# Rescheduling the trunk phase of a hand-synchronised GLA/SGU/MoE kernel: gate-row sums, the last SGU mix, router preparation and the routing bias

A Trainium2 kernel in raw Bass, reviewed for correctness before it was run.

## The reference

~~~python
import jax, jax.numpy as jnp
from jax import lax
import numpy as np
D_MODEL = 1024
BATCH = 1
SEQ = 128
DEPTH = 1
DEC_BATCH = 1
DEC_SEQ = 512
PAST_LEN = 128
GRID_W = 64
D_MIX = D_MODEL
GLA_HEADS = 4
GLA_WIDTH = D_MIX // 2
GLA_DV = GLA_WIDTH // GLA_HEADS
GLA_DK = GLA_DV // 2
GLA_LOWRANK = 16
GLA_GATE_NORM = 16.0
GLA_CHUNK = 64
SGU_WIDTH = D_MIX - GLA_WIDTH
SGU_GROUPS = 4
SGU_CH = SGU_WIDTH // SGU_GROUPS
SGU_CHUNK = 128
N_EXPERTS = 16
EC_CAPACITY_FACTOR = 2
D_EXPERT = 2048
EPS = 1e-6
QK_W = GLA_HEADS * GLA_DK
OFF_Q = 0
OFF_K = OFF_Q + QK_W
OFF_V = OFF_K + QK_W
OFF_G = OFF_V + GLA_WIDTH
OFF_AF = OFF_G + GLA_WIDTH
OFF_AB = OFF_AF + GLA_LOWRANK
OFF_U = OFF_AB + GLA_LOWRANK
OFF_SV = OFF_U + SGU_WIDTH
D_IN = OFF_SV + SGU_WIDTH
kernel_name = "hybrid_gla_sgu_ecmoe_diffusion_step"
def rmsnorm(x, w):
    xf = x.astype(jnp.float32)
    y = xf * lax.rsqrt(jnp.mean(xf * xf, axis=-1, keepdims=True) + EPS)
    return (y * w.astype(jnp.float32)).astype(x.dtype)
def grid_sincos(n_tokens, dtype):
    rows = n_tokens // GRID_W
    r = jnp.broadcast_to(jnp.arange(rows, dtype=jnp.float32)[:, None], (rows, GRID_W)).reshape(-1)
    col = jnp.broadcast_to(jnp.arange(GRID_W, dtype=jnp.float32)[None, :], (rows, GRID_W)).reshape(-1)
    nf = D_MODEL // 4
    omega = 1.0 / (10000.0 ** (jnp.arange(nf, dtype=jnp.float32) / nf))
    def emb(p):
        a = p[:, None] * omega[None, :]
        return jnp.concatenate([jnp.sin(a), jnp.cos(a)], axis=-1)
    return jnp.concatenate([emb(r), emb(col)], axis=-1).astype(dtype)
def gla_chunked(q, k, v, log_a, s0):
    b, T, H, DK = q.shape
    DV = v.shape[-1]
    n = T // GLA_CHUNK
    f32 = jnp.float32
    q = q.astype(f32).reshape(b, n, GLA_CHUNK, H, DK)
    k = k.astype(f32).reshape(b, n, GLA_CHUNK, H, DK)
    v32 = v.astype(f32).reshape(b, n, GLA_CHUNK, H, DV)
    cum = jnp.cumsum(log_a.astype(f32).reshape(b, n, GLA_CHUNK, H, DK), axis=2)
    qe = q * jnp.exp(cum)
    ke = k * jnp.exp(-cum)
    mask = jnp.tril(jnp.ones((GLA_CHUNK, GLA_CHUNK), dtype=bool))
    att = jnp.einsum('bnihd,bnjhd->bnhij', qe, ke)
    att = jnp.where(mask[None, None, None], att, 0.0)
    o_intra = jnp.einsum('bnhij,bnjhe->bnihe', att, v32)
    last = cum[:, :, -1]
    kd = k * jnp.exp(last[:, :, None] - cum)
    ds = jnp.einsum('bnjhd,bnjhe->bnhde', kd, v32)
    def step(S, inp):
        dec, d = inp
        return dec[..., None] * S + d, S
    s_fin, s_starts = lax.scan(step, s0.astype(f32),
                               (jnp.moveaxis(jnp.exp(last), 1, 0), jnp.moveaxis(ds, 1, 0)))
    o_inter = jnp.einsum('bnihd,nbhde->bnihe', qe, s_starts)
    out = (o_intra + o_inter).reshape(b, T, H, DV)
    return out.astype(v.dtype), s_fin.astype(v.dtype)
def sgu_chunked(u_in, v_in, norm_w, ws, bs):
    b, T, _ = u_in.shape
    u = jax.nn.gelu(u_in)
    v = rmsnorm(jax.nn.gelu(v_in).reshape(b, T, SGU_GROUPS, SGU_CH), norm_w.reshape(SGU_GROUPS, SGU_CH))
    v = v.reshape(b, T // SGU_CHUNK, SGU_CHUNK, SGU_GROUPS, SGU_CH)
    vm = jnp.einsum('gpq,bnqgc->bnpgc', ws, v) + bs.T[None, None, :, :, None]
    return u * vm.reshape(b, T, SGU_WIDTH)
def ec_moe(x, router_w, w1, w3, w2):
    b, T, D = x.shape
    N = b * T
    xf = x.reshape(N, D)
    probs = jax.nn.softmax(jnp.matmul(xf.astype(jnp.float32), router_w.astype(jnp.float32)), axis=-1)
    cap = EC_CAPACITY_FACTOR * N // N_EXPERTS
    gates, idx = lax.top_k(probs.T, cap)
    xe = xf[idx]
    h = jax.nn.silu(jnp.einsum('ecd,edf->ecf', xe, w1)) * jnp.einsum('ecd,edf->ecf', xe, w3)
    ye = jnp.einsum('ecf,efd->ecd', h, w2) * gates[..., None].astype(x.dtype)
    out = jnp.zeros_like(xf).at[idx.reshape(-1)].add(ye.reshape(-1, D))
    return out.reshape(b, T, D)
def trunk_layer(x, mod, s0_f, s0_b, norm1_w, w_in, wa2_f, ba_f, wa2_b, ba_b, gla_norm_w,
                sgu_norm_w, sgu_ws, sgu_bs, w_out, norm2_w, router_w, w1, w3, w2):
    b, T, _ = x.shape
    shift1, scale1, gate1, shift2, scale2, gate2 = jnp.split(mod[:, None, :].astype(x.dtype), 6, axis=-1)
    h = rmsnorm(x, norm1_w) * (1.0 + scale1) + shift1
    p = jnp.matmul(h, w_in)
    q = p[..., OFF_Q:OFF_Q + QK_W].reshape(b, T, GLA_HEADS, GLA_DK) * (GLA_DK ** -0.5)
    k = p[..., OFF_K:OFF_K + QK_W].reshape(b, T, GLA_HEADS, GLA_DK)
    v = p[..., OFF_V:OFF_V + GLA_WIDTH].reshape(b, T, GLA_HEADS, GLA_DV)
    g = p[..., OFF_G:OFF_G + GLA_WIDTH]
    la_f = jax.nn.log_sigmoid((jnp.matmul(p[..., OFF_AF:OFF_AF + GLA_LOWRANK], wa2_f) + ba_f).astype(jnp.float32)) / GLA_GATE_NORM
    la_b = jax.nn.log_sigmoid((jnp.matmul(p[..., OFF_AB:OFF_AB + GLA_LOWRANK], wa2_b) + ba_b).astype(jnp.float32)) / GLA_GATE_NORM
    la_f = la_f.reshape(b, T, GLA_HEADS, GLA_DK)
    la_b = la_b.reshape(b, T, GLA_HEADS, GLA_DK)
    o_f, s_f = gla_chunked(q, k, v, la_f, s0_f)
    o_b, s_b = gla_chunked(jnp.flip(q, 1), jnp.flip(k, 1), jnp.flip(v, 1), jnp.flip(la_b, 1), s0_b)
    o = rmsnorm(o_f + jnp.flip(o_b, 1), gla_norm_w).reshape(b, T, GLA_WIDTH) * jax.nn.silu(g)
    s = sgu_chunked(p[..., OFF_U:OFF_U + SGU_WIDTH], p[..., OFF_SV:OFF_SV + SGU_WIDTH], sgu_norm_w, sgu_ws, sgu_bs)
    x = x + gate1 * jnp.matmul(jnp.concatenate([o, s], axis=-1), w_out)
    h2 = rmsnorm(x, norm2_w) * (1.0 + scale2) + shift2
    x = x + gate2 * ec_moe(h2, router_w, w1, w3, w2)
    return x, s_f, s_b
def setup_inputs(seed: int = 0) -> dict:
    key = jax.random.key(seed)
    ks = jax.random.split(key, 32)
    f32 = jnp.float32
    nrm = lambda i, shape, s: jax.random.normal(ks[i], shape, f32) * s
    st_shape = (DEC_BATCH, DEPTH, GLA_HEADS, GLA_DK, GLA_DV)
    return {
        "x_prompt": nrm(0, (BATCH, SEQ, D_MODEL), 1.0),
        "x_sample": nrm(1, (DEC_BATCH, DEC_SEQ, D_MODEL), 1.0),
        "state_gla_fwd": nrm(2, st_shape, 0.5),
        "state_gla_bwd": nrm(3, st_shape, 0.5),
        "c": nrm(4, (DEC_BATCH, D_MODEL), 1.0),
        "c_ctx": nrm(5, (D_MODEL,), 1.0),
        "ada_w": nrm(6, (DEPTH, D_MODEL, 6 * D_MODEL), 0.5 * D_MODEL ** -0.5),
        "ada_b": nrm(7, (DEPTH, 6 * D_MODEL), 0.02),
        "norm1_w": 1.0 + nrm(8, (DEPTH, D_MODEL), 0.02),
        "w_in": nrm(9, (DEPTH, D_MODEL, D_IN), D_MODEL ** -0.5),
        "gla_wa2_f": nrm(10, (DEPTH, GLA_LOWRANK, QK_W), GLA_LOWRANK ** -0.5),
        "gla_ba_f": nrm(11, (DEPTH, QK_W), 0.1),
        "gla_wa2_b": nrm(12, (DEPTH, GLA_LOWRANK, QK_W), GLA_LOWRANK ** -0.5),
        "gla_ba_b": nrm(13, (DEPTH, QK_W), 0.1),
        "gla_norm_w": 1.0 + nrm(14, (DEPTH, GLA_DV), 0.02),
        "sgu_norm_w": 1.0 + nrm(15, (DEPTH, SGU_WIDTH), 0.02),
        "sgu_ws": nrm(16, (DEPTH, SGU_GROUPS, SGU_CHUNK, SGU_CHUNK), SGU_CHUNK ** -0.5),
        "sgu_bs": 1.0 + nrm(17, (DEPTH, SGU_GROUPS, SGU_CHUNK), 0.02),
        "w_out": nrm(18, (DEPTH, D_MIX, D_MODEL), D_MIX ** -0.5),
        "norm2_w": 1.0 + nrm(19, (DEPTH, D_MODEL), 0.02),
        "router_w": nrm(20, (DEPTH, D_MODEL, N_EXPERTS), D_MODEL ** -0.5),
        "exp_w1": nrm(21, (DEPTH, N_EXPERTS, D_MODEL, D_EXPERT), D_MODEL ** -0.5),
        "exp_w3": nrm(22, (DEPTH, N_EXPERTS, D_MODEL, D_EXPERT), D_MODEL ** -0.5),
        "exp_w2": nrm(23, (DEPTH, N_EXPERTS, D_EXPERT, D_MODEL), D_EXPERT ** -0.5),
        "final_norm_w": 1.0 + nrm(24, (D_MODEL,), 0.02),
    }
def reference(x_prompt, x_sample, state_gla_fwd, state_gla_bwd, c, c_ctx, ada_w, ada_b, norm1_w, w_in,
              gla_wa2_f, gla_ba_f, gla_wa2_b, gla_ba_b, gla_norm_w, sgu_norm_w, sgu_ws, sgu_bs, w_out,
              norm2_w, router_w, exp_w1, exp_w3, exp_w2, final_norm_w):
    def layer_params(l):
        return (norm1_w[l], w_in[l], gla_wa2_f[l], gla_ba_f[l], gla_wa2_b[l], gla_ba_b[l], gla_norm_w[l],
                sgu_norm_w[l], sgu_ws[l], sgu_bs[l], w_out[l], norm2_w[l], router_w[l],
                exp_w1[l], exp_w3[l], exp_w2[l])
    xp = x_prompt
    zero_state = jnp.zeros((xp.shape[0], GLA_HEADS, GLA_DK, GLA_DV), xp.dtype)
    ctx_f, ctx_b = [], []
    for l in range(DEPTH):
        mod_ctx = (jnp.matmul(jax.nn.silu(c_ctx), ada_w[l]) + ada_b[l])[None, :]
        xp, s_f, s_b = trunk_layer(xp, mod_ctx, zero_state, zero_state, *layer_params(l))
        ctx_f.append(s_f)
        ctx_b.append(s_b)
    y_prompt = rmsnorm(xp, final_norm_w)
    new_state_gla_fwd = jnp.stack(ctx_f, axis=1)
    new_state_gla_bwd = jnp.stack(ctx_b, axis=1)
    xs = x_sample + grid_sincos(x_sample.shape[1], x_sample.dtype)[None]
    for l in range(DEPTH):
        mod = jnp.matmul(jax.nn.silu(c), ada_w[l]) + ada_b[l]
        xs, _, _ = trunk_layer(xs, mod, state_gla_fwd[:, l], state_gla_bwd[:, l], *layer_params(l))
    y_sample = rmsnorm(xs, final_norm_w)
    return (y_prompt, y_sample, new_state_gla_fwd, new_state_gla_bwd)
_drawn_inputs = setup_inputs
def setup_inputs(seed=0):
    import zlib
    import numpy as np
    out = dict(_drawn_inputs(seed))
    spreads = {}
    factors = {'state_gla_fwd': 8.0,
     'state_gla_bwd': 8.0,
     'gla_norm_w': 8.0,
     'sgu_norm_w': 8.0,
     'sgu_bs': 8.0,
     'norm2_w': 8.0,
     'final_norm_w': 2.873}
    for name, (base, spread) in spreads.items():
        noise = np.random.default_rng([zlib.crc32(name.encode()), seed]).standard_normal(out[name].shape)
        drawn = base * np.exp(spread * noise) if base else spread * noise
        out[name] = __import__('jax').numpy.asarray(drawn.astype(out[name].dtype))
    for name, factor in factors.items():
        out[name] = (out[name] * factor).astype(out[name].dtype)
    return out
~~~

## The kernel before

This version passed the check below.

Parts that the change does not touch are left out, as marked.

~~~python
from contextlib import ExitStack
import numpy as np
import concourse.bass as bass
from concourse import mybir
ALU = mybir.AluOpType
ACT = mybir.ActivationFunctionType
F32 = mybir.dt.float32
I32 = mybir.dt.int32
U32 = mybir.dt.uint32
AX_X = mybir.AxisListType.X
P = 128
D = 1024
KT = D // P
SAMPLE, PROMPT = 512, 128
TILES = (SAMPLE + PROMPT) // P
ST = SAMPLE // P
TOK = SAMPLE + PROMPT
HEADS, DK, DV = 4, 64, 128
CH = 64
CHUNKS = TOK // CH
SCH = SAMPLE // CH
LOWRANK = 16
GATE_NORM = 16.0
GROUPS = 4
EXPERTS = 16
FE = 2048
CAP_S, CAP_P = 2 * SAMPLE // EXPERTS, 2 * PROMPT // EXPERTS
SLOTS = CAP_S + CAP_P
GRID_W = 64
EPS = 1e-6
LAST = EXPERTS - 1
COL_QK, COL_V, COL_G, COL_A, COL_U, COL_SV = 0, 512, 1024, 1536, 1568, 2080
BANKS = 8
ADA_ORDER = list(range(12))
PAIRS = KT // 2
CHUNK_F = 4096
RING = 6
TRUNK_RING = 3
ZERO_PRODUCTS = 5
V_C, V_CCTX, V_ADAB, V_N1, V_BS, V_BA, V_GLAW, V_ROWS = 0, 8, 16, 64, 72, 76, 80, 81
C_ROWS = V_ADAB
GATE1, SHIFT2, SCALE2, GATE2 = 16, 24, 32, 40
def shift1(kt):
    return 4 * (kt // 2) + kt % 2
def shape_constants():
    j = np.arange(P)[:, None]
    i = np.arange(P)[None, :]
    same = (j // CH) == (i // CH)
    ident = np.eye(P, dtype=np.float32)
    fwd = (same & (j <= i)).astype(np.float32)
    bwd = (same & (j > i)).astype(np.float32)
    keep = np.broadcast_to((np.arange(TOK) % CH != 0).astype(np.float32), (P, TOK))
    table = np.concatenate([ident, fwd, bwd, keep], axis=1).astype(np.float32)
    nf = D // 4
    omega = (1.0 / (np.float32(10000.0) ** (np.arange(nf, dtype=np.float32) / np.float32(nf)))).astype(np.float32)
# ... lines 56 to 62 left out
FRONT = {("cvec",): 1, ("posC",): 4, ("posR", 0): 5, ("posR", 1): 6, ("posR", 2): 7, ("posR", 3): 0, ("vec",): 1, ("adaR", 0): 1,
# ... lines 64 to 66 left out
SUMMED = range(4, 10)
PLACED = {("out", ST, 0): 0, ("out", ST, 1): 1, ("pS",): 2, ("mT", ST, 0): 4, ("mT", ST, 1): 5, ("adaR", 10): 3, ("slotsS",): 7,
          ("adaT", 10): 6, ("adaR", 11): 3, ("g2", 0): 4, ("g2", 2): 5, ("adaT", 11): 6, ("g2", 1): 2, ("g2", 3): 3, ("XS", 0): 4, ("XS", 1): 7, ("hT", ST, 0): 5,
          ("hT", ST, 1): 6, ("lgT", ST): 4, ("logit", ST): 4, ("pP",): 7, ("slots",): 5, ("XP",): 6}
def job_numbers():
    names = list(FRONT)
    names += [("qkP",), ("wsT",)]
    names += [("aS",), ("aP",)] + [("zS", h) for h in range(HEADS)] + [("zP",)]
    names += [("v", t) for t in range(TILES)]
    names += [("g", t) for t in range(TILES)] + [("sum", 6)]
    names += [("kd", t) for t in range(TILES)] + [("sum", 7)] + [("ds", n) for n in range(CHUNKS)] + [("sum", 8)]
    names += [("u", 0)] + [("g1", qd) for qd in range(4)] + [("u", t) for t in range(1, TILES)]
    names += [(name, t) for t in range(2) for name in ("attF", "attB")]
    names += [("sv", 0), ("sum", 9), ("sv", 1), ("mix", 0), ("o", 0)] + [(name, t - i) for t in range(2, TILES) for i, name in enumerate(("sv", "mix"))]
    names += [("mix", ST), ("bias_two",), ("mT", 0, 0), ("mT", 0, 1), ("bias",)]
    for t in range(2, TILES + 1):
        if t < TILES:
            names += [("attF", t), ("attB", t)]
        names += [("o", t - 1)] + ([("logit", t - 4)] if t >= 4 else []) + [("out", t - 2, 0)]
        if t < TILES:
            names += [("mT", t - 1, 0), ("mT", t - 1, 1)]
        if t >= 3:
            names += [("hT", t - 3, 0), ("hT", t - 3, 1)]
        names += [("out", t - 2, 1)]
        if t >= 3:
            names += [("lgT", t - 3)]
    names += [("hT", ST - 1, 0), ("hT", ST - 1, 1), ("logit", ST - 2), ("lgT", ST - 1), ("logit", ST - 1), ("pS",), ("mT", ST, 0), ("mT", ST, 1), ("adaR", 10), ("out", ST, 0), ("out", ST, 1)]
    names += [("slotsS",), ("adaT", 10), ("adaR", 11), ("g2", 0), ("g2", 2), ("adaT", 11), ("g2", 1), ("g2", 3)]
    names += [("XS", 0), ("XS", 1), ("hT", ST, 0), ("hT", ST, 1), ("lgT", ST), ("logit", ST), ("pP",), ("slots",), ("XP",)]
# ... lines 96 to 103 left out
JOB, TRUNK_IN_BANK = job_numbers()
ROLES = [["R1_0"], ["R3_0"], ["R1_1"], ["R3_1"], ["R1_2"], ["R3_2"], ["Y_A"], ["Y_B"]]
ROLE_BANK = {role: b for b, roles in enumerate(ROLES) for role in roles}
# ... lines 107 to 109 left out
OUT_ORDER = [ST] + list(range(ST))
PART = 32
PADDED = 3 * PART
PARTS = 3
EXPERT_CHUNKS = [(which, k2) for k2 in range(KT // 2) for which in range(2)]
ADA = [("ada", 512 * c) for c in range(12)]
EXTRA = ("first", "second")
TRUNK_CHUNKS = [(ADA[0], 0), (ADA[1], 1), (("in", COL_QK), 2), (ADA[2], "first"), (ADA[3], "second"), (ADA[4], 0), (("in", COL_V), 1),
                (ADA[5], 2), (("in", COL_G), 0), (ADA[6], 1), (ADA[7], 2), (ADA[8], 1), (("in", COL_U), 0), (("in", COL_SV), 2), (ADA[9], 1),
                (("out", 0), 0), (("out", 512), 1), (ADA[10], 2), (ADA[11], 2)]
CHUNK_OF = {c: n for n, (c, slot) in enumerate(TRUNK_CHUNKS)}
CHUNK_SLOT = [slot for c, slot in TRUNK_CHUNKS]
# ... lines 122 to 126 left out
EXPERT_SLOT = [3, 4, 5, 0, 1, 2]
LOADS_BEFORE = [CHUNK_SLOT.count(s) for s in range(RING)]
EXPERT_LOADS = 12
def trunk_kernel(nc, x_prompt, x_sample, s0_f, s0_b, c, c_ctx, ada_w, ada_b, norm1_w, w_in, wa2_f, ba_f,
                 wa2_b, ba_b, gla_norm_w, sgu_norm_w, sgu_ws, sgu_bs, w_out, norm2_w, router_w, w1, w3, w2,
                 final_norm_w, table, pos_row, pos_col, y_prompt, y_sample, new_f, new_b):
    with ExitStack() as ctx:
        def sb(name, cols):
            return ctx.enter_context(nc.sbuf_tensor(name, [P, cols], F32))
        def sem(name):
            return ctx.enter_context(nc.semaphore(name))
# ... lines 138 to 243 left out
        psum = ctx.enter_context(nc.psum_tensor("psum", [P, BANKS, 512], F32))
        xn2_dram = nc.dram_tensor("xn2_dram", [TOK, D], F32, kind="Internal").ap()
        acc_dram = nc.dram_tensor("acc_dram", [TOK, D], F32, kind="Internal").ap()
# ... lines 247 to 419 left out
        def _(sp):
# ... lines 421 to 454 left out
            def load_expert_chunk(m, expert):
                slot = EXPERT_SLOT[m % RING]
                if m < 8:
                    which, k2 = EXPERT_CHUNKS[m]
                    src = (w1, w3)[which][0, bass.ds(expert, 1)].rearrange("a (p k) n -> p (a k) n", p=P)[:, 2 * k2:2 * k2 + 2, :]
                    dst = chunk(slot).rearrange("p (k n) -> p k n", k=2)
                else:
                    src = w2[0, bass.ds(expert, 1)].rearrange("a (p k) n -> p (a k) n", p=P)[:, (m - 8) * 4:(m - 8) * 4 + 4, :]
                    dst = chunk(slot).rearrange("p (k n) -> p k n", k=4)
                sp.dma_start(dst, src).then_inc(slot_loaded[slot], 16)
# ... lines 465 to 488 left out
                sp.dma_start(dst, y_out[:, t, :]).then_inc(y_saved, 16)
            sp.wait_ge(y_saved, 16 * TILES)
            sp.wait_ge(state_saved, 32)
            sp.wait_ge(last_saved, 32)
        @block.gpsimd
        def _(pool):
            nc.gpsimd.memset(zeros, 0.0).then_inc(zeros_ready, 1)
            nc.gpsimd.memset(silu_c, 0.0).then_inc(silu_c_zeroed, 1)
            nc.gpsimd.memset(a_up, 0.0).then_inc(wa_zeroed, 1)
            nc.gpsimd.memset(gate1_sums, 0.0).then_inc(gate1_zeroed, 1)
            pool.wait_ge(wa_zeroed, 1)
            pool.wait_ge(gate1_zeroed, 1)
            pool.wait_ge(mod_ready, PAIRS)
            for w in range(2):
                pool.dma_start(gate1_sums[0:1, w, :], ada_b[:, 128 * GATE1:128 * GATE1 + D]).then_inc(gate1_bias_loaded, 16)
            for gr in range(4):
                lo = gr * PART
                pool.dma_start(a_up[lo:lo + LOWRANK, :, 0:DK], wa2_f[0].rearrange("r (h n) -> r h n", n=DK)).then_inc(wa_loaded, 16)
                pool.dma_start(a_up[lo + LOWRANK:lo + 2 * LOWRANK, :, DK:P], wa2_b[0].rearrange("r (h n) -> r h n", n=DK))\
                    .then_inc(wa_loaded, 16)
            pool.dma_start(w_a, in_k[:, :, COL_A:COL_A + 2 * LOWRANK]).then_inc(wa_loaded, 16)
            pool.dma_start(router, router_w[0].rearrange("(p k) e -> p k e", k=KT)).then_inc(router_loaded, 16)
            for i, src in enumerate((norm2_w[0], ada_b[0, 128 * SHIFT2:128 * SHIFT2 + D], ada_b[0, 128 * SCALE2:128 * SCALE2 + D])):
                pool.dma_start(vecs2[:, i, :], src.rearrange("(p k) -> p k", k=KT)).then_inc(vecs2_loaded, 16)
            pool.dma_start(sgu_w, sgu_norm_w.to_broadcast([P, 512])).then_inc(sguw_loaded, 16)
            wait_filled(pool, JOB["adaR", 3])
            nc.gpsimd.memset(att, 0.0).then_inc(pool_zeroed, 1)
            pool.wait_ge(ident_loaded, 16)
            nc.gpsimd.tensor_scalar(twice_diag, ident, 1.0, None, ALU.add).then_inc(twice_diag_ready, 1)
            pool.wait_ge(twice_diag_ready, 1)
            def double_diagonal(t):
                wait_stored(pool, JOB["attF", t])
                wait_stored(pool, JOB["attB", t])
                nc.gpsimd.tensor_tensor(att[:, t % 2, :, :], att[:, t % 2, :, :], twice_diag[:, None, :].to_broadcast([P, HEADS, P]), ALU.mult)\
                    .then_inc(att_ready, 1)
            def save_rows(t):
# ... lines 525 to 539 left out
            wait_filled(pool, JOB["o", ST])
            nc.gpsimd.memset(xe[:, :, SLOTS:PADDED], 0.0).then_inc(xe_zeroed, 1)
            pool.wait_ge(xn2_saved, 16 * ST)
            wait_stored(pool, JOB["slotsS",])
            pool.indirect_dma_start(out=xe_rows[0:CAP_S, :], out_offset=None, in_=xn2_dram[0:SAMPLE, :],
                                    in_offset=bass.IndirectOffsetOnAxis(ap=slot_first_s[0:CAP_S, 0:1], axis=0)).then_inc(gathered, 16)
            save_rows(ST)
            pool.dma_start(final_w, final_norm_w.rearrange("(a n) -> a n", a=1).to_broadcast([P, D])).then_inc(final_loaded, 16)
            pool.wait_ge(xn2_saved, 16 * TILES)
            pool.wait_ge(slots_ready, 2)
# ... lines 550 to 576 left out
        def _(pe):
# ... lines 578 to 589 left out
            def ada_turn(c5):
# ... lines 591 to 595 left out
                filled(mm, n)
            def sum_rows(c5):
                pe.wait_ge(ada_step, 2 * KT * (c5 - 3))
                n = JOB["sum", c5]
# ... lines 600 to 696 left out
            for gr in range(GROUPS):
                mm = nc.tensor.transpose(bank(n)[:, gr * P:(gr + 1) * P], ws[:, gr, :], ident)
            filled(mm, n)
            pe.wait_ge(wa_loaded, 16 * 9)
# ... lines 701 to 718 left out
                mm = nc.tensor.matmul(bank(n)[:, hd * P:(hd + 1) * P], a_up[:, hd, :], aT[:, SAMPLE:TOK], start=True, stop=True)
            filled(mm, n)
            project("v", COL_V)
            project("g", COL_G)
            pe.wait_ge(ones_ready, 1)
            sum_rows(6)
            pe.wait_ge(kdT_ready, 1)
            kdT = rem.rearrange("p (h n) -> p h n", h=HEADS)
            for t in range(TILES):
                n = JOB["kd", t]
                wait_bank_free(pe, n)
                for hd in range(HEADS):
                    mm = nc.tensor.transpose(bank(n)[:, hd * P:(hd + 1) * P], kdT[:, hd, t * P:(t + 1) * P], ident)
                filled(mm, n)
            sum_rows(7)
            for t in range(TILES):
                jobs = (JOB["ds", 2 * t], JOB["ds", 2 * t + 1])
                wait_stored(pe, JOB["v", t])
                wait_stored(pe, JOB["kd", t])
                for n in jobs:
                    wait_bank_free(pe, n)
                for hd in range(HEADS):
                    for half, n in enumerate(jobs):
                        rows = slice(half * CH, (half + 1) * CH)
                        mm = nc.tensor.matmul(bank(n)[:, hd * P:(hd + 1) * P], kd[rows, t, hd, :],
                                              v[rows, t, hd * P:(hd + 1) * P], start=True, stop=True)
                        if hd == HEADS - 1:
                            filled(mm, n)
            def gate_rows(name, gate, quarters):
                for qd in quarters:
                    n = JOB[name, qd]
                    wait_bank_free(pe, n)
                    for j in range(4):
                        mm = nc.tensor.matmul(bank(n)[:, j * P:(j + 1) * P],
                                              mod[:, gate + 4 * (qd % 2) + j, qd // 2:qd // 2 + 1].to_broadcast([P, P]), ident,
                                              start=True, stop=True)
                    filled(mm, n)
# ... lines 756 to 765 left out
            def gla_out(t):
# ... lines 767 to 779 left out
                filled(mm, n)
            def mix_channels(t):
                n = JOB["mix", t]
                pe.wait_ge(sgu_vn_ready, t + 1)
                wait_bank_free(pe, n)
# ... lines 785 to 788 left out
            def gate1_products():
                pe.wait_ge(ada_step, 4 * KT)
                for w in range(2):
                    for half in range(2):
                        n = JOB["g1", 2 * w + half]
                        wait_bank_free(pe, n)
                        filled(nc.tensor.matmul(bank(n), ones.to_broadcast([P, P]), gate1_sums[:, w, half * 512:(half + 1) * 512],
                                                start=True, stop=True), n)
            sum_rows(8)
            project("u", COL_U, [0])
            gate1_products()
# ... lines 800 to 805 left out
            project("sv", COL_SV, [0])
            sum_rows(9)
            project("sv", COL_SV, [1])
            mix_channels(0)
            pe.wait_ge(fin_ready, 1)
            gla_out(0)
            for t in range(2, TILES):
                project("sv", COL_SV, [t])
                mix_channels(t - 1)
            mix_channels(ST)
            def spare_products(name, at, count):
                wait_bank_free(pe, JOB[name, at])
                for i in range(count):
                    nc.tensor.matmul(bank(JOB[name, at])[:, 0:3 * P], ident, consts[:, 0:3 * P], start=True, stop=True)
            def mix_turn(t):
                pe.wait_ge(o_ready, t + 1)
                pe.wait_ge(s_ready, t + 1)
                for half in range(2):
                    n = JOB["mT", t, half]
                    wait_bank_free(pe, n)
                    src = o_rows(t) if half == 0 else s[:, t, :]
                    for j in range(4):
                        mm = nc.tensor.transpose(bank(n)[:, j * P:(j + 1) * P], src[:, j * P:(j + 1) * P], ident)
                    filled(mm, n)
            def mix_out(t, half):
                wait_stored(pe, JOB["mT", t, 0])
                wait_stored(pe, JOB["mT", t, 1])
                w = wait_trunk_chunk(pe, CHUNK_OF["out", 512 * half])
                n = JOB["out", t, half]
# ... lines 835 to 840 left out
            def route_turn(t):
                pe.wait_ge(x1_ready, t + 1)
                for half in range(2):
                    n = JOB["hT", t, half]
                    wait_bank_free(pe, n)
                    for j in range(4):
                        kt = 4 * half + j
                        mm = nc.tensor.transpose(bank(n)[:, j * P:(j + 1) * P], by_row(x[:, t, :])[:, kt, :], ident)
                    filled(mm, n)
            def route_parts(t):
# ... lines 851 to 854 left out
                for i in range(2):
                    for gr in range(4):
                        kt = 4 * i + gr
                        mm = nc.tensor.matmul(bank(n)[gr * PART:(gr + 1) * PART, 0:P], router_amp[:, kt].rearrange("p w e -> p (w e)"), h2T[:, kt, :],
                                              start=(i == 0), stop=(i == 1))
                filled(mm, n)
            def route_sum(t):
# ... lines 862 to 864 left out
                wait_stored(pe, JOB["lgT", t])
                filled(nc.tensor.matmul(bank(n)[:, 0:EXPERTS], logit_parts, group_sum[:, w * EXPERTS:(w + 1) * EXPERTS], start=True, stop=True), n)
            def route_bias_sums():
                n = JOB["bias_two",]
                wait_bank_free(pe, n)
                for kt in range(KT):
                    mm = nc.tensor.matmul(bank(n)[0:2, 0:EXPERTS], mod[:, SHIFT2 + kt, 0:2], router[:, kt, :], start=(kt == 0), stop=(kt == KT - 1))
                filled(mm, n)
            def route_bias():
                wait_stored(pe, JOB["bias_two",])
                n = JOB["bias",]
                wait_bank_free(pe, n)
                for w in range(2):
                    mm = nc.tensor.matmul(bank(n)[:, w * EXPERTS:(w + 1) * EXPERTS], ident[0:2, w:w + 1].to_broadcast([2, P]), bias_two,
                                          start=True, stop=True)
                filled(mm, n)
            pe.wait_ge(mod_summed, 8)
            pe.wait_ge(router_loaded, 16)
            route_bias_sums()
            mix_turn(0)
            route_bias()
            for t in range(2, TILES + 1):
                if t < TILES:
                    attention(t)
                gla_out(t - 1)
                if t >= 4:
                    route_sum(t - 4)
                mix_out(t - 2, 0)
                if t < TILES:
                    mix_turn(t - 1)
                if t >= 3:
                    route_turn(t - 3)
                mix_out(t - 2, 1)
                if t == 3:
                    pe.wait_ge(router_amp_ready, 1)
                    pe.wait_ge(group_sum_ready, 1)
                if t >= 3:
                    route_parts(t - 3)
# ... lines 903 to 910 left out
            for t in range(ST):
                mm = nc.tensor.transpose(bank(n)[0:EXPERTS, t * P:(t + 1) * P], probs[:, t, 0:EXPERTS], ident)
            filled(mm, n)
            mix_turn(ST)
# ... lines 915 to 919 left out
            wait_bank_free(pe, n)
            filled(nc.tensor.transpose(bank(n)[:, 0:EXPERTS], top_rows[:, 0, :], ident[0:EXPERTS, 0:EXPERTS]), n)
            ada_turn(10)
            ada_product(11)
# ... lines 924 to 1043 left out
        def _(act):
            steps = [0]
            def link(ins):
                steps[0] += 1
                ins.then_inc(act_step, 1)
                act.wait_ge(act_step, steps[0])
            act.dma_start(ident, table[:, 0:P]).then_inc(ident_loaded, 16)
            for row, src in vec_sources:
                act.dma_start(vec_rows[row:row + src.shape[0], 0:src.shape[1]], src).then_inc(c_loaded if row < C_ROWS else vecs_loaded, 16)
# ... lines 1053 to 1119 left out
            link(nc.scalar.activation(rem, rem, ACT.Exp, scale=-1.0))
            nc.scalar.activation(rem, rem, ACT.Ln, bias=1.0).then_inc(z_ln, 1)
            def store_v(t):
                n = JOB["v", t]
# ... lines 1124 to 1139 left out
            for t in range(TILES):
                n = JOB["kd", t]
                wait_filled(act, n)
                stored(nc.scalar.copy(kd[:, t, :, :], bank(n).rearrange("p (h n) -> p h n", h=HEADS)), n)
            act.wait_ge(qe_ready, 1)
            act.wait_ge(ke_ready, 1)
            for ck in range(CHUNKS):
                n = JOB["ds", ck]
                wait_filled(act, n)
                src = bank(n).rearrange("p (h e) -> p h e", h=HEADS)
# ... lines 1150 to 1164 left out
                    for qd in range(4):
                        n = JOB["g1", qd]
                        wait_filled(act, n)
                        stored(nc.scalar.copy(gate1_rows[:, qd // 2, (qd % 2) * 512:(qd % 2) * 512 + 512], bank(n)), n)
            def mix_store(t):
                n = JOB["mT", t, 0]
                wait_filled(act, n)
                if t == 1:
                    act.wait_ge(state_saved, 32)
                if t >= 2:
                    wait_filled(act, JOB["out", t - 2, 1])
                stored(nc.scalar.activation(mixT[:, t % 2, 0:4, :], bank(n).rearrange("p (k n) -> p k n", k=4), ACT.Identity,
                                            bias=0.0, scale=vecs[:, V_GLAW:V_GLAW + 1]), n)
                n = JOB["mT", t, 1]
                wait_filled(act, n)
                stored(nc.scalar.copy(mixT[:, t % 2, 4:8, :], bank(n).rearrange("p (k n) -> p k n", k=4)), n)
            def square(t):
                act.wait_ge(x1_ready, t + 1)
                nc.scalar.activation(xn2[:, t, :], x[:, t, :], ACT.Square, accum_out=stats[:, 96:97]).then_inc(x1_squared, 1)
# ... lines 1184 to 1188 left out
            def o_store(t):
                n = JOB["o", t]
                wait_filled(act, n)
                if t >= 3:
                    wait_filled(act, JOB["mT", t - 2, 0])
                stored(nc.scalar.copy(o_rows(t), bank(n)), n)
                act.wait_ge(o_recip, t + 1)
# ... lines 1196 to 1202 left out
            for t in range(TILES):
# ... lines 1204 to 1208 left out
                if t == 1:
                    o_store(0)
            mix_store(0)
            for t in range(2, TILES + 1):
                o_store(t - 1)
# ... lines 1214 to 1227 left out
            for qd, dst in ((0, gate2_s), (2, gate2_p), (1, gate2_s), (3, gate2_p)):
# ... lines 1229 to 1234 left out
                stored(ins, n)
            act.wait_ge(router_amp_ready, 1)
            n = JOB["XS", 1]
            wait_filled(act, n)
# ... lines 1239 to 1276 left out
        def _(dve):
            steps = [0]
            def link(ins):
                steps[0] += 1
                ins.then_inc(vec_step, 1)
                dve.wait_ge(vec_step, steps[0])
            def mean_recip(out, sums, width, then, own=link):
                own(nc.vector.tensor_scalar(out, sums, 1.0 / width, EPS, ALU.mult, ALU.add))
                nc.vector.reciprocal(out, out).then_inc(then, 1)
# ... lines 1286 to 1307 left out
            def sum_ada(c5):
# ... lines 1309 to 1313 left out
                if c5 == 4:
                    dve.wait_ge(silu_c_ready, 1)
                    dve.wait_ge(gate1_bias_loaded, 32)
                if c5 in (8, 9):
                    wait_filled(dve, JOB["sum", 6 if c5 == 8 else 8])
                first = 2 * KT * (c5 - 4)
                for kt in range(KT):
                    for w in range(2):
# ... lines 1322 to 1329 left out
                        ins.then_inc(ada_step, 1)
            def store_sum(c5):
                base, i = (SHIFT2, 1) if c5 < 8 else (SCALE2, 2)
                own, other = (slice(64 * half, 64 * half + 64) for half in (c5 % 2, 1 - c5 % 2))
# ... lines 1334 to 1338 left out
                wait_stored(dve, n)
                nc.vector.tensor_copy(mod[own, base:base + KT, 1], sum_turned[other, :, 0]).then_inc(sum_moved, 1)
                nc.vector.tensor_tensor(mod[own, base:base + KT, 0], sum_turned[own, :, 0], vecs2[own, i, :], ALU.add)
                dve.wait_ge(sum_moved, c5 - 5)
# ... lines 1343 to 1410 left out
            dve.wait_ge(z_ln, 1)
            link(nc.vector.scalar_tensor_tensor(z, z, 0.0, rem, ALU.min, ALU.subtract))
            for hd in range(HEADS):
                ins = nc.vector.tensor_tensor_scan(cum3[:, hd, :], keep, z3[:, hd, :], 0.0, ALU.mult, ALU.add)
            link(ins)
            cum4 = cum.rearrange("p (m n) -> p m n", n=CH)
            z4 = z.rearrange("p (m n) -> p m n", n=CH)
            rem4 = rem.rearrange("p (m n) -> p m n", n=CH)
            total = stats[:, 40:80]
            link(nc.vector.tensor_copy(total, cum4[:, :, CH - 1]))
            tot_b = stats[:, 40:80, None].to_broadcast([P, HEADS * CHUNKS, CH])
            link(nc.vector.tensor_tensor(cum4[DK:P], tot_b[DK:P], cum4[DK:P], ALU.subtract))
            nc.vector.tensor_tensor(cum4[DK:P], cum4[DK:P], z4[DK:P], ALU.add).then_inc(cum_ready, 1)
            dve.wait_ge(cum_ready, 1)
# ... lines 1425 to 1430 left out
            nc.vector.tensor_tensor(q2, q2, z, ALU.mult).then_inc(qe_ready, 1)
            dve.wait_ge(exp_rem, 1)
            nc.vector.tensor_tensor(rem, k2, rem, ALU.mult).then_inc(kdT_ready, 1)
            dve.wait_ge(exp_neg, 1)
            dve.wait_ge(kdT_ready, 1)
            nc.vector.tensor_tensor(k2, k2, cum, ALU.mult).then_inc(ke_ready, 1)
            sum_ada(6)
            sum_ada(7)
            store_sum(6)
            sum_ada(8)
            store_sum(7)
            store_sum(8)
            dve.wait_ge(qe_ready, 1)
            dve.wait_ge(ke_ready, 1)
            link(nc.vector.memset(states[0:DK, SCH, :, :], 0.0))
            link(nc.vector.memset(states[DK:P, SCH + 1, :, :], 0.0))
            dve.wait_ge(s0_loaded, 32)
            dve.wait_ge(decay_ready, 1)
            for ck in range(CHUNKS):
                wait_stored(dve, JOB["ds", ck])
            def advance(rows, dst, src, ck):
                for hd in range(HEADS):
# ... lines 1453 to 1456 left out
            for i in range(SCH - 1):
                advance(lower, states[:, i + 1], states[:, i], i)
                link(advance(upper, states[:, SCH - 2 - i], states[:, SCH - 1 - i], SCH - 1 - i))
            advance(lower, fin, states[:, SCH + 1], SCH + 1)
            advance(upper, fin, states[:, SCH], SCH).then_inc(fin_ready, 1)
            def mask(t):
                for name, m in (("attF", mask_f), ("attB", mask_b)):
# ... lines 1464 to 1467 left out
                    elif t >= 2:
                        wait_filled(dve, JOB["o", t - 2])
                    stored(nc.vector.copy_predicated(att[:, t % 2, :, :], m[:, None, :].to_broadcast([P, HEADS, P]),
                                                     bank(n).rearrange("p (h n) -> p h n", h=HEADS)), n)
            def head_norm(t):
                ot, squares = o_rows(t), keep[:, 0:512] if t == 0 else o_sq
                wait_stored(dve, JOB["o", t])
                link(nc.vector.tensor_tensor(squares, ot, ot, ALU.mult))
                link(nc.vector.tensor_reduce(stats[:, 104:108], squares.rearrange("p (g n) -> p g n", g=HEADS), AX_X, ALU.add))
                mean_recip(stats[:, 104:108], stats[:, 104:108], DV, o_recip)
                dve.wait_ge(o_rs, t + 1)
                o3 = ot.rearrange("p (g n) -> p g n", g=HEADS)
                link(nc.vector.tensor_tensor(o3, o3, stats[:, 108:112, None].to_broadcast([P, HEADS, P]), ALU.mult))
                nc.vector.tensor_tensor(ot, ot, g[:, t, :], ALU.mult).then_inc(o_ready, 1)
            sum_ada(9)
            dve.wait_ge(pool_zeroed, 1)
            mask(0)
            mask(1)
            def mix_store(t):
                n = JOB["mix", t]
                wait_filled(dve, n)
                stored(nc.vector.tensor_tensor(sgu_sq, bank(n), sgu_w, ALU.mult), n)
                wait_stored(dve, n)
                for gr in range(GROUPS):
                    cols = slice(gr * P, (gr + 1) * P)
                    ins = nc.vector.scalar_tensor_tensor(s[:, t, cols], sgu_sq[:, cols], vecs[:, V_BS + gr:V_BS + gr + 1],
                                                         s[:, t, cols], ALU.add, ALU.mult)
                ins.then_inc(s_ready, 1)
                dve.wait_ge(s_ready, t + 1)
            dve.wait_ge(sguw_loaded, 16)
            for t in range(TILES):
                wait_stored(dve, JOB["sv", t])
                sv = s_vn(t)
                link(nc.vector.tensor_tensor(sgu_sq, sv, sv, ALU.mult))
                link(nc.vector.tensor_reduce(stats[:, 80:84], sgu_sq.rearrange("p (g n) -> p g n", g=GROUPS), AX_X, ALU.add))
                mean_recip(stats[:, 80:84], stats[:, 80:84], P, sgu_recip)
                dve.wait_ge(sgu_rs, t + 1)
                sv3 = sv.rearrange("p (g n) -> p g n", g=GROUPS)
                nc.vector.tensor_tensor(sv3, sv3, stats[:, 84:88, None].to_broadcast([P, GROUPS, P]), ALU.mult)\
                    .then_inc(sgu_vn_ready, 1)
                if t >= 1:
                    mix_store(t - 1)
                if t == 1:
                    head_norm(0)
                    store_sum(9)
                    dve.wait_ge(mod_summed, 8)
            mix_store(ST)
            def second_amps():
                link(nc.vector.scalar_tensor_tensor(amp2, mod[:, SCALE2:SCALE2 + KT, :], 1.0,
                                                    vecs2[:, 0, :, None].to_broadcast([P, KT, 2]), ALU.add, ALU.mult))
                dve.wait_ge(router_loaded, 16)
                for w in range(2):
                    ins = nc.vector.tensor_tensor(router_amp[:, :, w, :], router, amp2[:, :, w:w + 1].to_broadcast([P, KT, EXPERTS]), ALU.mult)
                ins.then_inc(router_amp_ready, 1)
            def residual(t, half):
                w = 0 if t < ST else 1
                n = JOB["out", t, half]
                cols = slice(half * 512, (half + 1) * 512)
                wait_filled(dve, n)
                stored(nc.vector.tensor_tensor(out_tmp[:, half, :], bank(n), gate1_rows[:, w, cols], ALU.mult), n)
                wait_stored(dve, n)
                ins = nc.vector.tensor_tensor(x[:, t, cols], x[:, t, cols], out_tmp[:, half, :], ALU.add)
                if half == 0:
# ... lines 1531 to 1544 left out
                if t > 0:
                    wait_filled(dve, JOB["logit", t - 1])
                stored(nc.vector.tensor_copy(logit_parts, bank(n)[:, 0:P]), n)
            def store_logits(t):
                n = JOB["logit", t]
                wait_filled(dve, n)
                dve.wait_ge(x1_rs, t + 1)
                stored(nc.vector.scalar_tensor_tensor(logits[:, t, :], bank(n)[:, 0:EXPERTS], x1_scale[:, t:t + 1],
                                                      bias_rows[:, 0 if t < ST else 1, :], ALU.mult, ALU.add), n)
            second_amps()
            nc.vector.tensor_reduce(group_sum, ident.rearrange("p (g c) -> p c g", g=4), AX_X, ALU.add).then_inc(group_sum_ready, 1)
            n = JOB["bias_two",]
            wait_filled(dve, n)
            stored(nc.vector.tensor_copy(bias_two, bank(n)[0:2, 0:EXPERTS]), n)
            for t in range(2, TILES + 1):
                if t < TILES:
                    mask(t)
                if t >= 4:
                    store_logits(t - 4)
                head_norm(t - 1)
                if t == 2:
                    for qd in range(4):
                        wait_stored(dve, JOB["g1", qd])
                    n = JOB["bias",]
                    wait_filled(dve, n)
                    stored(nc.vector.tensor_copy(bias_rows, bank(n)[:, 0:2 * EXPERTS].rearrange("p (w e) -> p w e", w=2)), n)
                    wait_stored(dve, n)
                if t == TILES:
                    wait_filled(dve, JOB["mT", ST - 1, 1])
                    nc.vector.memset(top_rows, 0.0)
                    for a in range(4):
                        ins = nc.vector.memset(quarter_at[:, a, :], float(a))
                    link(ins)
                residual(t - 2, 0)
                if t >= 3:
# ... lines 1580 to 1585 left out
            def softmax(lo, hi):
                n = hi - lo
                part = logits[:, lo:hi]
                top = stats[:, 112 + lo:112 + hi]
                link(nc.vector.tensor_reduce(top, part, AX_X, ALU.max))
                nc.vector.tensor_tensor(part, part, top[:, :, None].to_broadcast([P, n, EXPERTS]), ALU.subtract).then_inc(max_ready, 1)
                dve.wait_ge(exp_ready, 1 if lo == 0 else 2)
                total = stats[:, 120 + lo:120 + hi]
                link(nc.vector.tensor_reduce(total, part, AX_X, ALU.add))
                link(nc.vector.reciprocal(total, total))
                nc.vector.tensor_tensor(probs[:, lo:hi, 0:EXPERTS], part, total[:, :, None].to_broadcast([P, n, EXPERTS]), ALU.mult)\
                    .then_inc(probs_ready, 1)
            def top_round(work, r, name=None):
                eight = slice(8 * r, 8 * r + 8)
                values = work if name is None else bank(JOB[name,])[0:EXPERTS, 0:work.shape[1]]
                if name is not None:
                    wait_filled(dve, JOB[name,])
                link(nc.vector.max(top_val[:, eight], values))
                nc.vector.max_index(top_at[:, eight], top_val[:, eight], values)
                ins = nc.vector.match_replace(out=work, in_to_replace=top_val[:, eight], in_values=values, imm_value=-1.0)
# ... lines 1606 to 1715 left out
            def expert_work(expert, last=False):
                expert_steps = [0]
                PER_EXPERT = 2
# ... lines 1719 to 1782 left out
_INS = ["x_prompt", "x_sample", "state_gla_fwd", "state_gla_bwd", "c", "c_ctx", "ada_w", "ada_b", "norm1_w", "w_in",
        "gla_wa2_f", "gla_ba_f", "gla_wa2_b", "gla_ba_b", "gla_norm_w", "sgu_norm_w", "sgu_ws", "sgu_bs", "w_out",
        "norm2_w", "router_w", "exp_w1", "exp_w3", "exp_w2", "final_norm_w"]
_OUTS = [(1, PROMPT, D), (1, SAMPLE, D), (1, 1, HEADS, DK, DV), (1, 1, HEADS, DK, DV)]
def kernel(**inputs):
# ... lines 1788 to 1795 left out
    for name, a in named:
        arrays[f"in_{name}_dram"] = a
        args.append(nc.dram_tensor(f"in_{name}_dram", a.shape, _mybir.dt.from_np(a.dtype), kind="ExternalInput").ap())
    for i, shape in enumerate(_OUTS):
        args.append(nc.dram_tensor(f"out_{i}_dram", shape, F32, kind="ExternalOutput").ap())
# ... lines 1801 to 1804 left out
~~~

## The change

The change shortens stalls in the trunk by issuing work closer to when its inputs are ready and its results are needed. The seventh modulation sum moves between the second and third `kd` transposes. The last SGU mix moves inside the first pass of the output loop, the routing bias after the first output product, and the router scaling into the SGU loop. The gate1 bias loads go behind the other small loads on the Pool queue, and fewer zero products run on the tensor engine at the start. The job list is reordered to match, and one wait is added where a mix buffer could now be overwritten too early.

~~~diff
--- before.py
+++ after.py
@@ -35,9 +35,9 @@
 PAIRS = KT // 2
 CHUNK_F = 4096
 RING = 6
 TRUNK_RING = 3
-ZERO_PRODUCTS = 5
+ZERO_PRODUCTS = 2
 V_C, V_CCTX, V_ADAB, V_N1, V_BS, V_BA, V_GLAW, V_ROWS = 0, 8, 16, 64, 72, 76, 80, 81
 C_ROWS = V_ADAB
 GATE1, SHIFT2, SCALE2, GATE2 = 16, 24, 32, 40
 def shift1(kt):
@@ -73,17 +73,21 @@
     names += [("qkP",), ("wsT",)]
     names += [("aS",), ("aP",)] + [("zS", h) for h in range(HEADS)] + [("zP",)]
     names += [("v", t) for t in range(TILES)]
     names += [("g", t) for t in range(TILES)] + [("sum", 6)]
-    names += [("kd", t) for t in range(TILES)] + [("sum", 7)] + [("ds", n) for n in range(CHUNKS)] + [("sum", 8)]
+    names += [("kd", 0), ("kd", 1), ("sum", 7)] + [("kd", t) for t in range(2, TILES)] + [("ds", n) for n in range(CHUNKS)] + [("sum", 8)]
     names += [("u", 0)] + [("g1", qd) for qd in range(4)] + [("u", t) for t in range(1, TILES)]
     names += [(name, t) for t in range(2) for name in ("attF", "attB")]
     names += [("sv", 0), ("sum", 9), ("sv", 1), ("mix", 0), ("o", 0)] + [(name, t - i) for t in range(2, TILES) for i, name in enumerate(("sv", "mix"))]
-    names += [("mix", ST), ("bias_two",), ("mT", 0, 0), ("mT", 0, 1), ("bias",)]
+    names += [("bias_two",), ("mT", 0, 0), ("mT", 0, 1)]
     for t in range(2, TILES + 1):
         if t < TILES:
             names += [("attF", t), ("attB", t)]
+        if t == 2:
+            names += [("mix", ST)]
         names += [("o", t - 1)] + ([("logit", t - 4)] if t >= 4 else []) + [("out", t - 2, 0)]
+        if t == 2:
+            names += [("bias",)]
         if t < TILES:
             names += [("mT", t - 1, 0), ("mT", t - 1, 1)]
         if t >= 3:
             names += [("hT", t - 3, 0), ("hT", t - 3, 1)]
@@ -494,14 +498,10 @@
         def _(pool):
             nc.gpsimd.memset(zeros, 0.0).then_inc(zeros_ready, 1)
             nc.gpsimd.memset(silu_c, 0.0).then_inc(silu_c_zeroed, 1)
             nc.gpsimd.memset(a_up, 0.0).then_inc(wa_zeroed, 1)
-            nc.gpsimd.memset(gate1_sums, 0.0).then_inc(gate1_zeroed, 1)
             pool.wait_ge(wa_zeroed, 1)
-            pool.wait_ge(gate1_zeroed, 1)
             pool.wait_ge(mod_ready, PAIRS)
-            for w in range(2):
-                pool.dma_start(gate1_sums[0:1, w, :], ada_b[:, 128 * GATE1:128 * GATE1 + D]).then_inc(gate1_bias_loaded, 16)
             for gr in range(4):
                 lo = gr * PART
                 pool.dma_start(a_up[lo:lo + LOWRANK, :, 0:DK], wa2_f[0].rearrange("r (h n) -> r h n", n=DK)).then_inc(wa_loaded, 16)
                 pool.dma_start(a_up[lo + LOWRANK:lo + 2 * LOWRANK, :, DK:P], wa2_b[0].rearrange("r (h n) -> r h n", n=DK))\
@@ -510,8 +510,12 @@
             pool.dma_start(router, router_w[0].rearrange("(p k) e -> p k e", k=KT)).then_inc(router_loaded, 16)
             for i, src in enumerate((norm2_w[0], ada_b[0, 128 * SHIFT2:128 * SHIFT2 + D], ada_b[0, 128 * SCALE2:128 * SCALE2 + D])):
                 pool.dma_start(vecs2[:, i, :], src.rearrange("(p k) -> p k", k=KT)).then_inc(vecs2_loaded, 16)
             pool.dma_start(sgu_w, sgu_norm_w.to_broadcast([P, 512])).then_inc(sguw_loaded, 16)
+            nc.gpsimd.memset(gate1_sums, 0.0).then_inc(gate1_zeroed, 1)
+            pool.wait_ge(gate1_zeroed, 1)
+            for w in range(2):
+                pool.dma_start(gate1_sums[0:1, w, :], ada_b[:, 128 * GATE1:128 * GATE1 + D]).then_inc(gate1_bias_loaded, 16)
             wait_filled(pool, JOB["adaR", 3])
             nc.gpsimd.memset(att, 0.0).then_inc(pool_zeroed, 1)
             pool.wait_ge(ident_loaded, 16)
             nc.gpsimd.tensor_scalar(twice_diag, ident, 1.0, None, ALU.add).then_inc(twice_diag_ready, 1)
@@ -724,14 +728,15 @@
             sum_rows(6)
             pe.wait_ge(kdT_ready, 1)
             kdT = rem.rearrange("p (h n) -> p h n", h=HEADS)
             for t in range(TILES):
+                if t == 2:
+                    sum_rows(7)
                 n = JOB["kd", t]
                 wait_bank_free(pe, n)
                 for hd in range(HEADS):
                     mm = nc.tensor.transpose(bank(n)[:, hd * P:(hd + 1) * P], kdT[:, hd, t * P:(t + 1) * P], ident)
                 filled(mm, n)
-            sum_rows(7)
             for t in range(TILES):
                 jobs = (JOB["ds", 2 * t], JOB["ds", 2 * t + 1])
                 wait_stored(pe, JOB["v", t])
                 wait_stored(pe, JOB["kd", t])
@@ -811,9 +816,8 @@
             gla_out(0)
             for t in range(2, TILES):
                 project("sv", COL_SV, [t])
                 mix_channels(t - 1)
-            mix_channels(ST)
             def spare_products(name, at, count):
                 wait_bank_free(pe, JOB[name, at])
                 for i in range(count):
                     nc.tensor.matmul(bank(JOB[name, at])[:, 0:3 * P], ident, consts[:, 0:3 * P], start=True, stop=True)
@@ -881,16 +885,19 @@
             pe.wait_ge(mod_summed, 8)
             pe.wait_ge(router_loaded, 16)
             route_bias_sums()
             mix_turn(0)
-            route_bias()
             for t in range(2, TILES + 1):
                 if t < TILES:
                     attention(t)
+                if t == 2:
+                    mix_channels(ST)
                 gla_out(t - 1)
                 if t >= 4:
                     route_sum(t - 4)
                 mix_out(t - 2, 0)
+                if t == 2:
+                    route_bias()
                 if t < TILES:
                     mix_turn(t - 1)
                 if t >= 3:
                     route_turn(t - 3)
@@ -1170,8 +1177,9 @@
                 n = JOB["mT", t, 0]
                 wait_filled(act, n)
                 if t == 1:
                     act.wait_ge(state_saved, 32)
+                    act.wait_ge(s_ready, TILES)
                 if t >= 2:
                     wait_filled(act, JOB["out", t - 2, 1])
                 stored(nc.scalar.activation(mixT[:, t % 2, 0:4, :], bank(n).rearrange("p (k n) -> p k n", k=4), ACT.Identity,
                                             bias=0.0, scale=vecs[:, V_GLAW:V_GLAW + 1]), n)
@@ -1436,10 +1444,10 @@
             nc.vector.tensor_tensor(k2, k2, cum, ALU.mult).then_inc(ke_ready, 1)
             sum_ada(6)
             sum_ada(7)
             store_sum(6)
+            store_sum(7)
             sum_ada(8)
-            store_sum(7)
             store_sum(8)
             dve.wait_ge(qe_ready, 1)
             dve.wait_ge(ke_ready, 1)
             link(nc.vector.memset(states[0:DK, SCH, :, :], 0.0))
@@ -1493,8 +1501,15 @@
                     ins = nc.vector.scalar_tensor_tensor(s[:, t, cols], sgu_sq[:, cols], vecs[:, V_BS + gr:V_BS + gr + 1],
                                                          s[:, t, cols], ALU.add, ALU.mult)
                 ins.then_inc(s_ready, 1)
                 dve.wait_ge(s_ready, t + 1)
+            def second_amps():
+                link(nc.vector.scalar_tensor_tensor(amp2, mod[:, SCALE2:SCALE2 + KT, :], 1.0,
+                                                    vecs2[:, 0, :, None].to_broadcast([P, KT, 2]), ALU.add, ALU.mult))
+                dve.wait_ge(router_loaded, 16)
+                for w in range(2):
+                    ins = nc.vector.tensor_tensor(router_amp[:, :, w, :], router, amp2[:, :, w:w + 1].to_broadcast([P, KT, EXPERTS]), ALU.mult)
+                ins.then_inc(router_amp_ready, 1)
             dve.wait_ge(sguw_loaded, 16)
             for t in range(TILES):
                 wait_stored(dve, JOB["sv", t])
                 sv = s_vn(t)
@@ -1510,16 +1525,10 @@
                 if t == 1:
                     head_norm(0)
                     store_sum(9)
                     dve.wait_ge(mod_summed, 8)
-            mix_store(ST)
-            def second_amps():
-                link(nc.vector.scalar_tensor_tensor(amp2, mod[:, SCALE2:SCALE2 + KT, :], 1.0,
-                                                    vecs2[:, 0, :, None].to_broadcast([P, KT, 2]), ALU.add, ALU.mult))
-                dve.wait_ge(router_loaded, 16)
-                for w in range(2):
-                    ins = nc.vector.tensor_tensor(router_amp[:, :, w, :], router, amp2[:, :, w:w + 1].to_broadcast([P, KT, EXPERTS]), ALU.mult)
-                ins.then_inc(router_amp_ready, 1)
+                    second_amps()
+                    nc.vector.tensor_reduce(group_sum, ident.rearrange("p (g c) -> p c g", g=4), AX_X, ALU.add).then_inc(group_sum_ready, 1)
             def residual(t, half):
                 w = 0 if t < ST else 1
                 n = JOB["out", t, half]
                 cols = slice(half * 512, (half + 1) * 512)
@@ -1550,10 +1559,8 @@
                 wait_filled(dve, n)
                 dve.wait_ge(x1_rs, t + 1)
                 stored(nc.vector.scalar_tensor_tensor(logits[:, t, :], bank(n)[:, 0:EXPERTS], x1_scale[:, t:t + 1],
                                                       bias_rows[:, 0 if t < ST else 1, :], ALU.mult, ALU.add), n)
-            second_amps()
-            nc.vector.tensor_reduce(group_sum, ident.rearrange("p (g c) -> p c g", g=4), AX_X, ALU.add).then_inc(group_sum_ready, 1)
             n = JOB["bias_two",]
             wait_filled(dve, n)
             stored(nc.vector.tensor_copy(bias_two, bank(n)[0:2, 0:EXPERTS]), n)
             for t in range(2, TILES + 1):
@@ -1562,8 +1569,9 @@
                 if t >= 4:
                     store_logits(t - 4)
                 head_norm(t - 1)
                 if t == 2:
+                    mix_store(ST)
                     for qd in range(4):
                         wait_stored(dve, JOB["g1", qd])
                     n = JOB["bias",]
                     wait_filled(dve, n)
~~~

## The check

The check is the build for the chip, then a run in the instruction-level simulator with its race detector on. The run must end, and the outputs must be finite and agree with the reference within bounds. The ways it can end:

A. it passes
B. a data race: two accesses to the same memory (SBUF, PSUM or DRAM) that nothing orders, a PSUM bank conflict among them
C. a semaphore race: a wait that different increments can meet, or an increment or clear that is not ordered with a wait and can change what the wait sees
D. deadlock or hang: instructions wait on each other for ever, whether the build finds the cycle, the simulator stops, or the run times out
E. NaN or inf turns up in an output or on the way
F. wrong values: finite, but they differ from the reference by more than the check allows
G. a read of memory that was never written or still holds another tile's data, or an access out of bounds
H. the build refuses the kernel: no space, an operand or instruction that the hardware rules do not allow, or a check of the builder such as low-precision accumulation
I. the chip stops the program with an error

## The review, before the run

**Job list against tensor-engine order.** PSUM waits follow job numbers, so both orders must agree.
- Names now run `kd0, kd1, sum7, kd2..4, ds...`. PE calls `sum_rows(7)` at `t == 2` of the `kd` loop, so they match.
- Later names run `mix3, bias_two, mT00, mT01, attF2, attB2, mix4, o1, out00, bias, mT10`. PE runs `route_bias_sums`, `mix_turn(0)`, `attention(2)`, `mix_channels(ST)`, `gla_out(1)`, `mix_out(0, 0)`, `route_bias`, `mix_turn(1)`. They match.
- Both moves are permutations, nine names before `mT10` either way, so later jobs keep their list positions.

**Deadlock.** The allocator is not shown, so these bank predecessors assume rotation over eight banks.
- `sum7` follows `g0`. `kd2..kd4` follow `g1..g3`. `ds4` follows `sum7`, which DVE now stores before `sum_ada(8)`.
- `sum_rows(7)` waits for `ada_step` 2·8·4 = 64, which `sum_ada(7)` reaches. That is behind `exp_neg`, which ACT must issue before its `kd` copies, since after them it waits for `ke_ready`.
- `attF2` follows `mix1`, `attB2` follows `sv3`, `mix4` follows `mix2`, `o1` follows `sv4`, `out00` follows `mix3`. All are stored before DVE enters the loop. `bias` follows `bias_two`, also stored there.
- The new `act.wait_ge(s_ready, TILES)` needs DVE's `mix_store(ST)`, behind `head_norm(1)`. That needs ACT's `o_store(1)`, which precedes `mix_store(1)` on ACT. At `t == 0` the wait would have closed a cycle; at `t == 1` it does not.
- DVE waits for `bias` before `residual(0, 0)`. PE needs stored `mT0` and `bias_two` to reach it, and nothing that DVE does after that wait.

**Semaphore counts.**
- `store_sum` still runs 6, 7, 8, 9, so `sum_moved` meets `c5 - 5` = 1, 2, 3, 4. Back-to-back `store_sum` calls already occurred in the old code.
- `sum_ada(8)` keeps its wait on `sum 6`, and `sum_ada(9)` on `sum 8`.
- `s_ready` still reaches 5, from DVE alone. `router_amp_ready` and `group_sum_ready` still rise once.

**Data.**
- `gate1_sums`: the memset is followed by `pool.wait_ge(gate1_zeroed, 1)`, then two DMAs. DVE waits for `gate1_bias_loaded` 32 before `sum_ada(4)`. Pool reaches these lines after `mod_ready` with no further blocking wait.
- `second_amps` runs after `store_sum(9)` and `dve.wait_ge(mod_summed, 8)`, so its modulation input is complete. It keeps `router_loaded`.
- `mix_channels(ST)` still waits for `sgu_vn_ready` 5, supplied before the loop.
- `bias_rows` is still written before any `store_logits`.

**Least trusted place: lost implicit ordering on shared SBUF.** The old `route_bias` stood before `attention(2)` and waited for `bias_two`, stored after DVE's `mix_store(ST)`. So `o1` filled implied that the last SGU mix had finished. Now ACT's `o_rows(1)` and DVE's `o_sq` in `head_norm(1)` are written before `mix_store(ST)` reads `sgu_w`. `mixT` slot 0 can be written before PE's last `mix_channels`. `router_amp` is also written earlier.

The slot 1 overlap is closed by the new wait. PE finishes `mix_channels(ST)` before `gla_out(1)`, so an `o_rows(1)` or `o_sq` overlay on its operands is ordered. `head_norm(0)` uses `keep` before `second_amps`, and DVE waits for both of its accesses through `link`, so reuse of `keep` by router data would be safe.

What remains is `o_sq` or `o_rows(1)` over `sgu_w`, `mixT` slot 0 over the SGU operands, or `router_amp` over a live buffer. The shown code reveals no such overlay, though the allocations are omitted. The targeted slot 1 wait suggests that the overlays were considered.

**Remaining.** `ZERO_PRODUCTS` appears to count only warm-up products. The arithmetic, shapes and dtypes of the shown moved instructions are unchanged.

A 65%, B 17%, C 2%, D 5%, E 1%, F 6%, G 2%, H 1%, I 1%

Forecast: A

## The result

The version passed the check. It also gave the right result on a Trainium2 chip.

## An earlier try

An earlier version of this change failed with a data race:

~~~text
RaceCondition: Single-core race (core 0)
WRITE(both) without proper synchronization with prior op READ(both) which is DVE instruction #315, but this WRITE is only synchronized with DVE instructions through #313.
Prior Instruction I-3667 : DVE TensorScalarPtr wait:S[psum_stored6]>=15 out=[dt.float32@both_set+12288:[[15872, 128], [1, 128]]] in=[dt.float32@both_set+13824:[[15872, 128], [1, 128]], dt.float32@vecs_set+72:[[96, 128], [1, 1]], dt.float32@both_set+12288:[[15872, 128], [1, 128]]] op0=AluOpType.add reverse0=False op1=AluOpType.mult reverse1=False apply_transpose=False is_tensor_scalar_addr=False is_scalar_tensor_tensor=True is_tensor_tensor_scan=False negate_second_output=False 
Current Instruction I-2926 : ACT Activation wait:S[state_saved]>=32 out=[dt.float32@both_set+13824:[[15872, 128], [1, 512]]] in=[dt.float32@psum_set+1024:[[4096, 128], [1, 512]], 0, dt.float32@vecs_set+80:[[96, 128], [1, 1]], 0] func=ActivationFunctionType.Identity  update:S[psum_stored2]++1
~~~

From that version to this one:

~~~diff
--- before.py
+++ after.py
@@ -1172,18 +1172,19 @@
                     for qd in range(4):
                         n = JOB["g1", qd]
                         wait_filled(act, n)
                         stored(nc.scalar.copy(gate1_rows[:, qd // 2, (qd % 2) * 512:(qd % 2) * 512 + 512], bank(n)), n)
             def mix_store(t):
                 n = JOB["mT", t, 0]
                 wait_filled(act, n)
                 if t == 1:
                     act.wait_ge(state_saved, 32)
+                    act.wait_ge(s_ready, TILES)
                 if t >= 2:
                     wait_filled(act, JOB["out", t - 2, 1])
                 stored(nc.scalar.activation(mixT[:, t % 2, 0:4, :], bank(n).rearrange("p (k n) -> p k n", k=4), ACT.Identity,
                                             bias=0.0, scale=vecs[:, V_GLAW:V_GLAW + 1]), n)
                 n = JOB["mT", t, 1]
                 wait_filled(act, n)
                 stored(nc.scalar.copy(mixT[:, t % 2, 4:8, :], bank(n).rearrange("p (k n) -> p k n", k=4)), n)
             def square(t):
                 act.wait_ge(x1_ready, t + 1)
~~~

## Which parts matter

Each of these was run through the same check:

- the change without its part at lines 1514 to 1566 (from `mix_store(ST)`) of the kernel before: passed the check

## Why

**The place that decided it.** ACT's `mix_store(1)` writes `mixT` slot 1 while DVE's `mix_store(ST)` may still use `sgu_sq`. The earlier try, identical except for one line, failed there.

The race report identifies both sides:
- The ACT write waits on `state_saved`, which `mix_store` does only under `if t == 1`. It covers 512 columns from `both_set+13824`.
- The DVE instruction reads 128 columns from the same address. Its scalar at `vecs_set+72` is `V_BS` with `gr` 0, so it is the first `scalar_tensor_tensor` of a `mix_store`.

Slot 1 of `mixT` therefore lies over `sgu_sq`. The earlier `mix_store` calls are ordered by `o_ready`, so the reader is the one for tile `ST`.

**How the order was lost.** In the kernel before, DVE ran `mix_store(ST)` and then stored `bias_two`. PE's `route_bias` waited for that store ahead of `mix_turn(1)`, whose fill ACT awaits. A second path was `o_ready`: DVE ran `mix_store(ST)` ahead of `head_norm(1)`, and `mix_turn(1)` waits for the `o_ready` 2 that `head_norm(1)` raises. Either path carried the order.

After the change DVE stores `bias_two` first and runs `mix_store(ST)` after `head_norm(1)`, so both paths are lost. Of DVE's signals, PE's `mix_turn(1)` asks only for `o_ready` 2 and `s_ready` 2. The report fits this: ACT was synchronised through DVE #313, which would be the `o_ready` multiply. The product into `sgu_sq` would be #314 and the reading instruction is #315.

**Why it holds now.** `act.wait_ge(s_ready, TILES)` asks for 5. DVE raises `s_ready` once per `mix_store`, on its last column group, so 5 means that the last `mix_store` has finished. A threshold of `TILES - 1` would already be met before the output loop and would leave the race open (not run).

**Why the wait does not hang.**
- In code order, ACT runs `mix_store(0)` and then `o_store(1)` at the head of trip `t == 2`.
- DVE's `head_norm(1)` needs `o_store(1)` and is followed by `mix_store(ST)`.
- PE issues `mix_channels(ST)` before `gla_out(1)`, so `mix` is filled before `o` of tile 1.

Nothing in the printed code that DVE needs to reach `s_ready` 5 comes from ACT after the wait, and the run ended. Without the `t == 1` condition, ACT would stop in `mix_store(0)`, ahead of `o_store(1)`, while DVE stood in `head_norm(1)`. That would be a cycle (not run).

**Other places.**
- Job numbers: PE issues `sum_rows(7)` at `t == 2`, matching `("kd", 0), ("kd", 1), ("sum", 7)`. `mix`, `bias_two` and `bias` also match the list. The report's banks agree: `mix` of tile `ST` is on bank 6, and `mT10`, four jobs later, is on bank 2. A list out of step with PE would make bank waits name the wrong job (not run).
- `gate1_sums`: the memset, `pool.wait_ge(gate1_zeroed, 1)` and both DMAs moved together, still above Pool's `wait_filled`. DVE still waits for `gate1_bias_loaded` 32.
- `second_amps` follows `dve.wait_ge(mod_summed, 8)` and keeps its wait for `router_loaded`.

**The run with a part left out.** Without the part from `mix_store(ST)`, lines 1514 to 1566, the change also passed. The rest of the change therefore works without that DVE part. If the printed version's ACT wait was kept there, as the label suggests, this run does not test the wait; the earlier try does.

**Not settled.** The `gate1_sums` move, the `sum 7` move and the lower `ZERO_PRODUCTS` were not tested alone.

## On a chip

This version also gave the right result on a Trainium2 chip, so the simulator's pass is borne out for that run. Whether the earlier version without the `s_ready` wait would have gone wrong on a chip was not run, and a right result there would not show that every timing is ordered. This rests on the stated result and the race report, not on a skill page.

## The review in hindsight

The forecast was right, and the deciding step is sound: the review saw that the old `route_bias` wait on `bias_two` had ordered the last SGU mix. It did not name the second path, the `o_ready` 2 raised by `head_norm(1)`, which in the old code also ordered the slot 1 write. It concluded "The slot 1 overlap is closed by the new wait." The earlier try confirms that the overlap exists, and the pass of this version, one line apart, that the line closes it. The check for a cycle at `t == 0` against `t == 1` was also the right one for a newly added wait.

The review left `mixT` slot 0 and an overlay on `sgu_w` open, since the allocations are left out. The report narrows slot 0 afterwards. If slots of 8·128 columns are adjacent, slot 0 covers 12800 to 13824. That range touches neither `sgu_sq` at 13824 nor the last `s` block at 12288 to 12800. Remaining overlays are covered only by the pass under the race detector.

## What to carry to other kernels

When an instruction is moved past a wait or past a semaphore increment in a hand-synchronised kernel, list which later accesses on other engines relied on that wait or increment for their order. The signal may belong to another job, as `bias_two` of the routing bias and `o_ready` of tile 1 did here. Where buffers share memory and no other signal carries that order any more, give the overwriting engine a wait on the last reader, with a count that is reached only once that reader has finished. Then check in code order that the new wait stands behind everything its producer needs from the same engine.
